# A change to a kernel

A Trainium2 kernel in raw Bass. Each change is traced through the code before it is run; then its result is given, and at the end why.

## The inputs

From the reference program:

~~~python
D_MODEL = 1024
BATCH = 1
SEQ = 256
DEPTH = 1
RET_HEADS = 4
RET_HEAD_DIM = D_MODEL // 2 // RET_HEADS
RET_WIDTH = RET_HEADS * RET_HEAD_DIM
RET_CHUNK = 128
DN_HEADS = 4
DN_HEAD_DIM = D_MODEL // 2 // DN_HEADS
DN_WIDTH = DN_HEADS * DN_HEAD_DIM
DN_CHUNK = 64
CONV_WIDTH = 4
ROPE_THETA = 10000.0
N_GROUPS = 4
EXPERTS_PER_GROUP = 8
N_EXPERTS = N_GROUPS * EXPERTS_PER_GROUP
TOP_K = 2
D_EXPERT = D_MODEL // 2
N_MOD = 6
NORM_EPS = 1e-6
IN_COLS = 4 * RET_WIDTH + 4 * DN_WIDTH + 2 * DN_HEADS
N_MIXERS = 4
EPS = 1e-6
POOL_WINDOWS = (2, 4, 8, 16)
POOL_GROUP = D_MODEL // len(POOL_WINDOWS)
S5_GROUP = 16
S5_GROUPS = D_MODEL // S5_GROUP
S5_STATE = 64
S5_DT_MIN = 1e-3
S5_DT_MAX = 1e-1
LRU_WIDTH = D_MODEL
LRU_BLOCKS = 4
LRU_BLOCK = LRU_WIDTH // LRU_BLOCKS
LRU_CONV = 4
LRU_C = 8.0
SB_HEADS = 16
SB_HEAD_DIM = D_MODEL // SB_HEADS
SB_Q_BLOCK = 128
FFN_HIDDEN = 2816
FFN_CONV = 3
_drawn_inputs = setup_inputs
def setup_inputs(seed=0):
    out = dict(first_inputs(seed))
    for name, value in second_inputs(seed + 1).items():
        if name != "x":
            out[name + "_2"] = value
    return out
def setup_inputs(seed=0):
    import zlib
    import numpy as np
    out = dict(_drawn_inputs(seed))
    spreads = {}
    factors = {'norm1_w': 3.449,
     'dn_norm_w': 4.595,
     'norm2_w': 3.37,
     'b_group': 23.52,
     'b_expert': 4.678,
     'final_norm_w': 102.77,
     'norm_mix_g_2': 74.585,
     'norm_ffn_g_2': 17.694,
     'pool_b_2': 123.33,
     'ffn_conv_b_2': 34.54}
    for name, (base, spread) in spreads.items():
        noise = np.random.default_rng([zlib.crc32(name.encode()), seed]).standard_normal(out[name].shape)
        drawn = base * np.exp(spread * noise) if base else spread * noise
        out[name] = __import__('jax').numpy.asarray(drawn.astype(out[name].dtype))
    for name, factor in factors.items():
        out[name] = (out[name] * factor).astype(out[name].dtype)
    return out
~~~

## The kernel

This version passes the check below. Parts that the changes do not touch are left out, as marked.

~~~python
from contextlib import ExitStack
import numpy as np
import concourse.bass as bass
from concourse import mybir
ALU = mybir.AluOpType
ACT = mybir.ActivationFunctionType
AX = mybir.AxisListType.X
F32 = mybir.dt.float32
F32R = mybir.dt.float32r
I32 = mybir.dt.int32
U32 = mybir.dt.uint32
R = 4
SLOTS = 64
NBLK = 256 // SLOTS
NE = 32
SPARE = 9999.0
MIDDLE = NE // 2
SMALL_LOADS = 12 * 16
WINDOWS = (2, 4, 8, 16)
class Tally:
    def __init__(self, sem):
        self.sem, self.n, self.at = sem, 0, {}
    def up(self, *name):
        self.n += 1
        if name:
            self.at[name] = self.n
        return self.sem, 1
    def now(self):
        return self.sem, self.n
    def of(self, *name):
        return self.sem, self.at[name]
# ... lines 32 to 39 left out
    def take(self, name, keep):
        while self.turn % 8 in self.kept:
            self.turn += 1
        b = self.turn % 8
        self.turn += 1
        self.count[b] += 1
        self.at[name] = (b, self.count[b])
        if keep:
            self.kept.add(b)
        return b, self.count[b]
class Slots:
    def __init__(self):
        self.count, self.at, self.before, self.inside = {}, {}, {}, {}
    def place(self, name, s, transfers=1):
        self.count[s] = self.count.get(s, 0) + transfers
        self.before[name] = self.inside.get(s)
        self.inside[s] = name
        self.at[name] = (s, self.count[s])
class Route:
    def __init__(self, sem, p, jobs, done, bank_free, banks):
        self.p, self.jobs = p, jobs
        self.mm = done
        self.high_rows, self.low_rows, self.spread_ready = (sem(p + n) for n in ("high_rows", "low_rows", "spread_ready"))
        self.picked, self.silu_done = sem(p + "picked"), sem(p + "silu_done")
        self.bank_free, self.banks = bank_free, banks
    def drained(self, *name):
        b, k = self.banks.at[name]
        return self.bank_free[b], k
def weights_after(i):
    if i == NE - 2:
        return (NE - 1,)
    return (i + 2,) if i + 2 < NE - 1 else ()
def constants():
    p = np.arange(128)
    out = {}
    out["ident"] = np.eye(128)
# ... lines 76 to 84 stand in the diff
        same = (p[:, None] // (2 * b)) == (p[None, :] // (2 * b))
        masks.append(same & ((p[:, None] // b) % 2 == 0) & ((p[None, :] // b) % 2 == 1))
    out["masks"] = np.concatenate(masks, axis=1) * 1.0
# ... lines 88 to 90 left out
    for h in range(4):
        lg = np.log1p(-(2.0 ** (-5.0 - h)))
        dec.append(np.where(rel >= 0, np.exp(lg * np.maximum(rel, 0)), 0.0) * 128.0 ** -0.5)
# ... lines 94 to 98 left out
    out["places"] = np.tile((np.arange(128) % SLOTS)[None], (128, 1))
# ... lines 100 to 102 left out
def late_constants():
# ... lines 104 to 106 left out
    for w in WINDOWS:
# ... lines 108 to 110 left out
        own = np.where((u - (s + 128) >= 0) & (u - (s + 128) < w), 1.0 / w, 0.0) - (u == s + 128)
# ... lines 112 to 119 left out
def program(nc, I, out):
    where, n_const = layout()
    ctx = ExitStack()
    with ctx:
        def sb(name, shape, dt=F32):
            return ctx.enter_context(nc.sbuf_tensor(name, shape, dt))
        def sem(name):
            return ctx.enter_context(nc.semaphore(name))
# ... lines 128 to 134 left out
        X = sb("X", [128, 2, 1024])
        with ExitStack() as room_g:
            gates = room_g.enter_context(nc.sbuf_tensor("gates", [128, 2, 1024], F32))
# ... lines 138 to 141 left out
        S = sb("S", [128, 3250])
        posi = sb("posi", [128, 2], I32)
        row_of, gate_of = sb("row_of", [128, 128]), sb("gate_of", [128, 128])
        flag_i = sb("flag_i", [128, 1], I32)
        room_a = ctx.enter_context(ExitStack())
        def sa(name, shape):
            return room_a.enter_context(nc.sbuf_tensor(name, shape, F32))
        arena = sa("arena", [128, 3, 4096])
        proj = sa("proj", [128, 5, 2, 512])
# ... lines 151 to 153 left out
        with ExitStack() as room_h:
            hT = room_h.enter_context(nc.sbuf_tensor("hT", [128, 8, 256], F32))
        hTr = room_a.enter_context(nc.sbuf_tensor("hT_r", [128, 8, 256], F32R))
        CB = sa("consts2", [128, n_const - 258])
# ... lines 158 to 165 left out
        held_r = nc.dram_tensor("held_r", (128, 1280), F32, kind="Internal").ap()
        PS = [ctx.enter_context(nc.psum_tensor(f"ps{i}", [128, 512], F32)) for i in range(8)]
        def cst(name):
            a, n = where[name]
            return C[:, a:a + n] if a < 258 else CB[:, a - 258:a - 258 + n]
# ... lines 171 to 200 left out
        ident, incl, strict, ones = cst("ident"), cst("incl"), cst("strict"), cst("ones")
        eps, sel, half = cst("eps"), cst("sel"), cst("nhalf")
        masks = cst("masks").rearrange("p (l i) -> p l i", l=7)
# ... lines 204 to 215 left out
        VBT = qkv[:, 8:12, :].rearrange("p a b -> p (a b)").rearrange(by_heads, n=2, h=4)
        SQ = MX[:, :, :].rearrange("p n (a t) -> p (n a) t", t=256)
        WT = proj[:, 0:2, :, :].rearrange("p a n c -> p (a n c)")[:, 0:1536].rearrange("p (h c) -> p h c", h=4)
# ... lines 219 to 226 stand in the diff
        ss, rr = small(16), small(16)
        tms = [[small(8) for _ in range(3)] for _ in range(2)]
        cols, ccol = small(56), small(8)
# ... lines 230 to 249 left out
        def segment(seg, n):
            return proj[:, seg, n, :].rearrange(heads4, h=4)
# ... lines 252 to 258 stand in the diff
        pr, es, es2 = ws(2, 4, 8), ws(2, 8), ws(2, 8)
        m1, oh1, sc_1, m2_1 = ws(2, 1), ws(2, 8), ws(2, 8), ws(2, 1)
# ... lines 261 to 264 left out
        SM, slot, cnt = ws(2, 32), ws(2, 2), ws(1)
        pps, place_of = [ws(2, 32), ws(2, 32)], ws(2, 32)
        Q = [KT[:, i, :] for i in range(4)]
# ... lines 268 to 274 stand in the diff
        HD = [flat_p[0:SLOTS, 3072 + 512 * i:3584 + 512 * i] for i in range(2)]
        HTe = [flat_p[:, 4096 + 256 * i:4352 + 256 * i].rearrange("p (c s) -> p c s", c=4) for i in range(2)]
        SL = [RQ[0:SLOTS, 2 * i:2 * i + 2, :].rearrange("p a b -> p (a b)") for i in range(2)]
        YG = RQ[:, 6:8, :].rearrange("p a b -> p (a b)")
        SPREAD = [RQr[:, 4 + i, :] for i in range(2)]
# ... lines 280 to 294 left out
        mm, vd, ad, gd = (Tally(sem(n)) for n in ("matmuls_done", "vector_done", "scalar_done", "gpsimd_done"))
        bank_free = [sem(f"bank_free{b}") for b in range(8)]
        banks = Banks()
        slots = [ring[:, i, :] for i in range(R)] + [arena[:, i, :] for i in range(3)]
        slot_full = [sem(f"slot_full{s}") for s in range(R + 3)]
        half_full = [sem(f"half_full{s}") for s in range(R + 3)]
        units = Slots()
        HIGH = 3
        for name, s in ((("ada", 0), 0), (("ada", 1), 1), (("ada", 2), 2), (("ada", 3), HIGH), (("dn", 1), R + 1), (("dn", 0), R),
                        (("dn", 2), 0), (("proj", 2), 1), (("proj", 0), 2), (("proj", 1), 0), (("ada", 4), 1), (("ada", 5), 2),
                        (("ada", 6), 0), (("ada", 7), 1), (("proj", 3), 2), (("ada", 10), 0), (("ada", 8), 1), (("ada", 9), 0),
                        (("proj", 4), 2), (("ada", 11), 1), (("wo", 0), 0), (("wo", 1), 1)):
            units.place(name, s)
        units.inside[HIGH] = ("high",)
        phase_a = dict(units.count)
        parts = [(kind, i, half) for kind, i in (("proj", 2), ("proj", 0), ("proj", 1), ("proj", 3), ("proj", 4))
                 for half in range(2)] + [("wo", j, half) for half in range(2) for j in range(2)]
        def part_views(s):
            kind, i, half = parts[s]
            slot, cs = units.at[kind, i][0], slice(2048 * half, 2048 * half + 2048)
            high = ring_r[:, HIGH, 2048 * (s % 2):2048 * (s % 2) + 2048]
# ... lines 316 to 329 stand in the diff
        def filled(name):
            s, k = units.at[name]
            return slot_full[s], 16 * k
        def filled_half(name):
            s, k = units.at[name]
            return half_full[s], 16 * (k - phase_a.get(s, 0))
        def drained(*name):
            b, k = banks.at[name]
            return bank_free[b], k
        (const_in, stacks_in, mods_in, consts2_in, x_in, early_in, small_in, finals_in, ffn_gain_in,
         stored) = (sem(n) for n in ("const_in", "stacks_in", "mods_in", "consts2_in", "x_in", "early_in", "small_in",
                                     "finals_in", "ffn_gain_in", "stored"))
        ada_half = sem("ada_half")
        crep_ready, rows_ready, qk_ready, vn_ready, dn_rows, x1_ready = (
            sem(n) for n in ("crep_ready", "rows_ready", "qk_ready", "vn_ready", "dn_rows", "x1_ready"))
        chosen, places_ready, ffn_rows, split_ready, act_ready = (
            sem(n) for n in ("chosen", "places_ready", "ffn_rows", "split_ready", "act_ready"))
        silu_c, qkv_act, qk_squared, softplus_step, qk_exp, exp_decay, head_sq = (
            sem(n) for n in ("silu_c", "qkv_act", "qk_squared", "softplus_step", "qk_exp", "exp_decay", "head_sq"))
        gate_exp, second_sq, mix_rows, w_high, tap_ready, act_high = (
            sem(n) for n in ("gate_exp", "second_sq", "mix_rows", "w_high", "tap_ready", "act_high"))
        pow_ready, gate_rows, decay_ready, masked_ready, rotated, ret_rows, z_weighted, angles = (
            sem(n) for n in ("pow_ready", "gate_rows", "decay_ready", "masked_ready", "rotated", "ret_rows",
                             "z_weighted", "angles"))
        ab_zeroed, chunk_ready_a, chunk_ready_v = sem("ab_zeroed"), sem("chunk_ready_a"), sem("chunk_ready_v")
        rows_made, gated, router_scaled, h2_rows = (sem(n) for n in ("rows_made", "gated", "router_scaled", "h2_rows"))
        overflow_known, shares_ready = sem("overflow_known"), sem("shares_ready")
        split_high, split_low, rows_high, rows_low, mixed_high, gate2_in = (
            sem(n) for n in ("split_high", "split_low", "rows_high", "rows_low", "mixed_high", "gate2_in"))
        first_sq, third_sq, weighted_half, pool_scaled = (sem(n) for n in ("first_sq", "third_sq", "weighted_half", "pool_scaled"))
        main = Route(sem, "", [(e, 0) for e in range(NE)], mm, bank_free, banks)
        more = Route(sem, "more_", [(e, blk) for e in range(NE) for blk in range(1, NBLK)],
                     Tally(sem("more_matmuls_done")), [sem(f"more_bank_free{b}") for b in range(8)], Banks())
        more_full, more_used = [sem(f"more_full{i}") for i in range(3)], {}
        more_vd = Tally(sem("more_vector_done"))
        spilled, restored = sem("spilled"), sem("restored")
        more_places_ready, more_shares_ready = sem("more_places_ready"), sem("more_shares_ready")
        def tensor_program(pe):
            def take(*name, keep=False):
                b, k = banks.take(name, keep)
                if k > 1:
                    pe.wait_ge(bank_free[b], k - 1)
                return PS[b]
            def turn_over(n):
                b = banks.next()
                if banks.count[b]:
                    pe.wait_ge(bank_free[b], banks.count[b])
                for _ in range(n):
                    pe.matmul(PS[b][:, 0:256], ident, C[:, 0:256], start=True, stop=True)
# ... lines 379 to 410 left out
            def gate_total(j, src):
                ps = take("total", j)
                pe.wait_ge(*drained("ada", j))
                pe.matmul(ps[:, :], sel, src, start=True, stop=True).then_inc(*mm.up("total", j))
# ... lines 415 to 430 left out
            pe.transpose(ps[:, 0:56], stacks[0:56, 0, :], ident[0:56, 0:56]).then_inc(*mm.up("cols"))
# ... lines 432 to 527 left out
            def scores(h):
# ... lines 529 to 536 left out
            def retained(n):
                ps = take("ret", n)
                if n == 0:
# ... lines 540 to 544 left out
                    pe.wait_ge(*drained("proj", 2, 1))
# ... lines 546 to 569 left out
            for n in range(2):
                pe.wait_ge(masked_ready, n + 1)
# ... lines 572 to 574 left out
            for level in range(1, 7):
                L2 = LT[level % 2]
                for n in range(2):
                    pe.wait_ge(masked_ready, 2 * level + n + 1)
# ... lines 579 to 647 left out
            def w_out(n, j, g):
# ... lines 649 to 655 left out
                i = four_chunks(wo[n, j], s, n, 2, final=(g == 1))
                if g:
                    i.then_inc(*mm.up("wo", n, j))
# ... lines 659 to 661 left out
            turn_mixed(1, 0)
            wo = {(n, j): take("wo", n, j, keep=True) for n in range(2) for j in range(2)}
            for j in range(2):
# ... lines 665 to 670 stand in the diff
            def turn_x1(n):
                pe.wait_ge(x1_ready, n + 1)
                for g in range(2):
                    four_turned(("x1_turned", n, g), lambda c: eights(X[:, n, :], 4 * g + c))
            def logits(n):
                ps = take("logits", n)
                if n == 0:
                    pe.wait_ge(router_scaled, 1)
                pe.wait_ge(*drained("x1_turned", n, 0))
                pe.wait_ge(*drained("x1_turned", n, 1))
                for k in range(8):
                    i = pe.matmul(ps[:, 0:36], hT[:, k, tok(n)], WRS[:, k, :], start=(k == 0), stop=(k == 7))
                i.then_inc(*mm.up("logits", n))
# ... lines 684 to 691 left out
                              start=(k == 0), stop=(k == 7))
            i.then_inc(*mm.up("rb"))
            logits(0)
# ... lines 695 to 701 stand in the diff
            pe.matmul(ps[:, 32:64], ones, SM[:, 0, :], start=True, stop=False)
            pe.matmul(ps[:, 32:64], strict, SM[:, 1, :], start=False, stop=True).then_inc(*mm.up("rank"))
            ps = take("sizes")
            pe.matmul(ps[:, 0:32], ones, SM[:, 0, :], start=True, stop=False)
            pe.matmul(ps[:, 0:32], ones, SM[:, 1, :], start=False, stop=True).then_inc(*mm.up("sizes"))
            def places():
                ps = take("places", 0)
                for i in range(4):
                    pe.wait_ge(places_ready, i + 1)
                    pe.matmul(ps[:, 0:NE], Q[i], flat[i // 2][:, i % 2, :], start=(i == 0),
                              stop=(i == 3)).then_inc(*mm.up("places", 0, i))
            def shares():
                ps = take("shares", 0)
                for i in range(4):
                    pe.wait_ge(shares_ready, i + 1)
                    pe.matmul(ps[:, 0:NE], Q[i], flat[i // 2][:, i % 2, :], start=(i == 0),
                              stop=(i == 3)).then_inc(*mm.up("shares", 0, i))
            def more_lists(blk):
                for name, ready in (("places", more_places_ready), ("shares", more_shares_ready)):
# ... lines 721 to 723 left out
                    for i in range(4):
                        pe.wait_ge(ready, 4 * (blk - 1) + i + 1)
                        pe.matmul(PS[b][:, 0:NE], Q[i], flat[i // 2][:, i % 2, :], start=(i == 0),
                                  stop=(i == 3)).then_inc(*more.mm.up(name, blk, i))
            def aside():
# ... lines 729 to 739 stand in the diff
                with pe.If(some > 0):
                    for b in range(8):
# ... lines 742 to 746 left out
                    tensor_experts(pe, more, acc, len(more.jobs), None, None, None, None)
                    for b in range(8):
# ... lines 749 to 759 stand in the diff
            full = (more_full[s], 16 * (i + 1))
            return ring[:, s, :].rearrange("p (a b) -> p a b", b=1024 if kind == "w2" else 512), full, full
        def tensor_experts(pe, E, acc, high, aside, before_first, behind_first, middle):
            def take(*name, keep=False):
                b, k = E.banks.take(name, keep)
                if k > 1:
                    pe.wait_ge(E.bank_free[b], k - 1)
                return PS[b]
            def picks(p):
                if E is main and p == 0:
# ... lines 770 to 779 left out
            def up(i):
                u1, half1, full1 = expert_weights(E, "w1", i)
                u3, half3, full3 = expert_weights(E, "w3", i)
                ps = take("up", i)
                for k in range(8):
                    if k % 4 == 0:
                        pe.wait_ge(*E.drained("pick", i // 2, k // 4))
                        pe.wait_ge(*(half1 if k == 0 else full1))
                    pe.matmul(ps[0:SLOTS, :], XTe[i % 2][:, k, :], u1[:, k, :], start=(k == 0), stop=(k == 7))
                    if k % 4 == 0:
                        pe.wait_ge(*(half3 if k == 0 else full3))
                    t = pe.matmul(ps[64:64 + SLOTS, :], XTe[i % 2][:, k, :], u3[:, k, :], start=(k == 0), stop=(k == 7))
                    if k == 3:
                        t.then_inc(*E.mm.up("up_half", i))
                t.then_inc(*E.mm.up("up", i))
            def turn_h(i):
# ... lines 796 to 798 left out
                for c in range(4):
                    t = pe.transpose(ps[:, c * SLOTS:(c + 1) * SLOTS], src[:, c, :], ident[0:SLOTS, 0:SLOTS])
                t.then_inc(*E.mm.up("turn_h", i))
            def down(i):
                u2, half2, full2 = expert_weights(E, "w2", i)
                ps = take("down", i)
                pe.wait_ge(*E.drained("turn_h", i))
# ... lines 806 to 823 stand in the diff
                for n in range(2):
                    for j in range(2):
                        t = pe.matmul(acc[2 * n + j][:, :], SPREAD[i % 2][:, tok(n)], YB[i % 2][:, j, :], start=False, stop=final)
                        if final:
                            t.then_inc(*mm.up("x2", n, j))
# ... lines 829 to 856 left out
        def tensor_last(pe, take, turn_over):
# ... lines 858 to 861 left out
            pe.wait_ge(*filled(("mixer",)))
# ... lines 863 to 919 left out
            for a in range(2):
                for k in range(8):
                    i = pe.matmul(pss[a][:, 0:256], wl[:, k, a, :], HH[:, k, :], start=False, stop=(k == 7))
                i.then_inc(*mm.up("fin", 0, a))
            for h in range(1, 22):
                wh, wl = in_weights(h)
                for a in range(2):
# ... lines 927 to 931 left out
                    i.then_inc(*mm.up("fin", h, a))
            acc = [take("out", a) for a in range(4)]
# ... lines 934 to 949 left out
        def vector_program(ve):
            pow_at = [0]
            def full(*name):
                ve.wait_ge(*mm.of(*name))
                return PS[banks.at[name][0]]
            def free(*name):
                return bank_free[banks.at[name][0]], 1
# ... lines 957 to 974 left out
            def gate_total(j):
                g = gates[:, j // 6, 512 * (j % 2):512 * (j % 2) + 512]
                ve.tensor_tensor(g, full("total", j)[:, :], g, ALU.add).then_inc(*free("total", j))
# ... lines 978 to 1068 left out
            def scores(h):
                ps = full("scores", h)
                if h == 0:
                    ve.wait_ge(*mm.of("rq", 1, 1))
                ve.tensor_tensor(WT[:, h, 0:256], ps[:, 0:256], dec_r[:, h, :], ALU.mult)
                ve.tensor_tensor(WT[:, h, 256:384], ps[:, 256:384], dec_r[:, h, 0:128],
                                 ALU.mult).then_inc(*free("scores", h))
# ... lines 1076 to 1078 left out
            def head_sums(turn, n, junk):
                ve.wait_ge(head_sq, turn)
                ve.tensor_reduce(ss[:, 4 * n + 4:4 * n + 8], junk, AX, ALU.add).then_inc(*vd.up("head_sum", turn))
# ... lines 1082 to 1087 left out
            for n in range(2):
                ve.wait_ge(masked_ready, n + 1)
# ... lines 1090 to 1162 left out
            mixed_low(1, 1)
            ve.wait_ge(*drained("columns", 4))
            ve.scalar_tensor_tensor(modc[:, 3, :], modc[:, 3, :], 1.0, gain[:, 1, :], ALU.add,
# ... lines 1166 to 1171 stand in the diff
                ve.tensor_tensor(part_[:, j, :], ps[:, :], gates[:, 0, 512 * j:512 * j + 512], ALU.mult).then_inc(*free("wo", n, j))
                ve.wait_ge(*drained("wo", n, j))
                ve.tensor_tensor(X[:, n, 512 * j:512 * j + 512], X[:, n, 512 * j:512 * j + 512], part_[:, j, :],
# ... lines 1175 to 1178 left out
            def copy_x1(n):
                ps = full("x1_turned", n, 1)
                ve.tensor_copy(hT[:, 4:8, tok(n)], ps[:, :].rearrange("p (c t) -> p c t", c=4)).then_inc(*free("x1_turned", n, 1))
# ... lines 1182 to 1190 left out
            for n in range(2):
                ve.scalar_tensor_tensor(L[:, n, :], full("logits", n)[:, 0:36], rr[:, n:n + 1], rb, ALU.mult, ALU.add).then_inc(*free("logits", n))
            ve.wait_ge(*drained("logits", 0))
            ve.wait_ge(*drained("logits", 1))
            def first_max(v, k, rev, m, oh, sc, m2_):
                ve.tensor_reduce(m[:, :, 0], v, AX, ALU.max).then_inc(*vd.up())
# ... lines 1197 to 1201 left out
                ve.tensor_reduce(m2_[:, :, 0], sc, AX, ALU.max).then_inc(*vd.up())
# ... lines 1203 to 1208 left out
            ve.tensor_reduce(es, pr.rearrange("p n g e -> p n e g"), AX, ALU.add).then_inc(*vd.up())
# ... lines 1210 to 1222 left out
            for i in range(2):
                vector_pick(ve, main, i)
# ... lines 1225 to 1227 left out
            ve.tensor_reduce(slot[:, 0, :], pps[0], AX, ALU.add).then_inc(*vd.up())
            ve.wait_ge(*drained("rank"))
            ve.tensor_reduce(slot[:, 1, :], pps[1], AX, ALU.add).then_inc(*vd.up())
            def places():
                ve.wait_ge(*vd.now())
                for i in range(4):
# ... lines 1234 to 1239 stand in the diff
            def of_block(to, blk):
                return to[:, :].rearrange("p (e b) -> p e b", b=NBLK)[:, :, blk]
            def share_masks():
                ve.wait_ge(*vd.now())
                for i in range(4):
                    k, n = i // 2, i % 2
                    ve.wait_ge(*mm.of("places", 0, i))
                    ve.tensor_scalar(Q[i], cst("places"), slot[:, k, n:n + 1], gate[:, k, n:n + 1], ALU.is_equal,
                                     ALU.mult).then_inc(shares_ready, 1)
            def shares():
                ve.wait_ge(*mm.of("shares", 0, 3))
                ve.tensor_copy(of_block(gate_of, 0), PS[banks.at["shares", 0][0]][:, 0:NE]).then_inc(*free("shares", 0))
            def more_lists(blk):
                ve.wait_ge(*(more_vd.now() if blk > 1 else vd.now()))
                ve.tensor_scalar(slot, slot, -float(SLOTS), None, ALU.add).then_inc(*more_vd.up())
                ve.wait_ge(*more_vd.now())
                for i in range(4):
                    k, n = i // 2, i % 2
                    ve.wait_ge(*(more.mm.of("shares", blk - 1, i) if blk > 1 else mm.of("shares", 0, i)))
                    ve.tensor_scalar(Q[i], cst("places"), slot[:, k, n:n + 1], cst("ids")[:, i:i + 1], ALU.is_equal,
                                     ALU.mult).then_inc(more_places_ready, 1)
                ve.wait_ge(*more.mm.of("places", blk, 3))
                b = more.banks.at["places", blk][0]
                ve.tensor_scalar(of_block(row_of, blk), PS[b][:, 0:NE], SPARE, None, ALU.add).then_inc(more.bank_free[b], 1)
                for i in range(4):
                    k, n = i // 2, i % 2
                    ve.tensor_scalar(Q[i], cst("places"), slot[:, k, n:n + 1], gate[:, k, n:n + 1], ALU.is_equal,
                                     ALU.mult).then_inc(more_shares_ready, 1)
                ve.wait_ge(*more.mm.of("shares", blk, 3))
# ... lines 1269 to 1275 stand in the diff
                ve.tensor_tensor(e2, m2, m1, ALU.subtract).then_inc(*vd.up("e2"))
                ve.wait_ge(gate_exp, 2)
                ve.tensor_reduce(zs[:, :, 0], eg, AX, ALU.add).then_inc(*vd.up())
# ... lines 1279 to 1284 left out
                ve.wait_ge(*vd.now())
                ve.tensor_tensor(gate[:, 1, :], gate[:, 0, :], e2[:, :, 0], ALU.mult).then_inc(*vd.up())
# ... lines 1287 to 1300 stand in the diff
                ve.wait_ge(finals_in, 48)
                ve.tensor_tensor(v_pb, v_pb, v_psc, ALU.mult).then_inc(*vd.up("bias_scaled"))
            def middle():
                ve.wait_ge(overflow_known, 1)
                some = ve.value_load(flag_i[0:1, 0:1], min_val=0, max_val=1)
                with ve.If(some > 0):
# ... lines 1307 to 1309 left out
                    ve.wait_ge(*more.drained("shares", NBLK - 1))
# ... lines 1311 to 1322 left out
        def vector_experts(ve, E, end, aside, places, gate_values, behind_first, middle):
            def full(*name):
                ve.wait_ge(*E.mm.of(*name))
                return PS[E.banks.at[name][0]]
            def free(*name):
                return E.bank_free[E.banks.at[name][0]], 1
            def up(i):
                ps = full("up", i)
                ve.wait_ge(E.silu_done, i + 1)
                if i > 1:
                    ve.wait_ge(*E.mm.of("turn_h", i - 2))
                ve.tensor_tensor(HD[i % 2], SL[i % 2], ps[64:64 + SLOTS, :], ALU.mult).then_inc(*free("up", i))
            def turn_h(i):
                ps = full("turn_h", i)
                if i > 1:
                    ve.wait_ge(*E.mm.of("down", i - 2))
                ve.tensor_copy(HTe[i % 2], ps[:, 0:4 * SLOTS].rearrange("p (c s) -> p c s", c=4)).then_inc(*free("turn_h", i))
            def gated_rows(i):
# ... lines 1341 to 1343 left out
                ve.tensor_scalar(SPREAD[i % 2], rows, row_of[:, col:col + 1], None, ALU.is_equal).then_inc(E.spread_ready, 1)
# ... lines 1345 to 1347 left out
                ve.scalar_tensor_tensor(YG, ps[:, :], gate_of[:, col:col + 1], g2x, ALU.mult, ALU.mult).then_inc(*free("down", i))
            def low_part(i):
                for j in range(2):
                    own, other = slice(64 * j, 64 * j + 64), slice(64 - 64 * j, 128 - 64 * j)
# ... lines 1352 to 1382 left out
        def pool_weights(ve, g):
            w = slots[units.at["mixer",][0]][:, 2048 + 512 * g:2560 + 512 * g].rearrange("p (c d) -> p c d", c=2)
            if g == 0:
                ve.wait_ge(*filled(("mixer",)))
            ve.tensor_tensor(w, w, v_psc[:, 256 * g:256 * g + 256].unsqueeze(1).to_broadcast([128, 2, 256]),
                             ALU.mult).then_inc(pool_scaled, 1)
        def vector_last(ve, full, free, newton):
            def weighted(n):
                h0 = col_range(0)
                ve.tensor_tensor(V[n][:, h0], full("x2", n, 0)[:, :], v_fin[:, h0], ALU.mult).then_inc(weighted_half, 1)
            def weighted_rest(n):
                h1, ps = col_range(1), full("x2", n, 1)
                ve.wait_ge(first_sq, n + 1)
                ve.tensor_tensor(V[n][:, h1], ps[:, :], v_fin[:, h1], ALU.mult).then_inc(*free("x2", n, 1))
            def mean_squares(n):
                m, t = pair_m[n], tms[n][2][:, 0:1]
                ve.wait_ge(first_sq, n + 1)
                ve.wait_ge(*drained("x2", n, 0))
# ... lines 1401 to 1505 left out
        def scalar_program(ac):
            def full(*name):
                ac.wait_ge(*mm.of(*name))
                return PS[banks.at[name][0]]
            def free(*name):
                return bank_free[banks.at[name][0]], 1
# ... lines 1512 to 1551 left out
            def higher(s):
                kind, i, _ = parts[s]
# ... lines 1554 to 1593 left out
            def project(seg, n):
                ac.activation(proj[:, seg, n, :], full("proj", seg, n)[:, :],
                              ACT.Silu if seg > 2 else ACT.Copy).then_inc(*free("proj", seg, n))
# ... lines 1597 to 1602 left out
            def turn_rotated(seg):
                for n in range(2):
                    ps = full("rq", seg, n)
                    ac.copy(RQ[:, 4 * seg:4 * seg + 4, tok(n)], v4(ps)).then_inc(*free("rq", seg, n))
# ... lines 1607 to 1677 left out
            row_squares("x1_sq", 0, src=X[:, 0, :], junk=MX[:, 0, :], to=ss[:, 0:1])
            for n in range(2):
                ps = full("x1_turned", n, 0)
                ac.copy(hT[:, 0:4, tok(n)], ps[:, :].rearrange("p (c t) -> p c t", c=4)).then_inc(*free("x1_turned", n, 0))
            ac.wait_ge(x1_ready, 2)
            row_squares("x1_sq", 1, src=X[:, 1, :], junk=MX[:, 1, :], to=ss[:, 1:2])
            ac.wait_ge(*vd.of("rr"))
# ... lines 1685 to 1691 stand in the diff
            ac.wait_ge(*drained("columns", 3))
            scalar_rows(ac, main, 0)
            ac.wait_ge(*vd.of("eg"))
            ac.activation(eg, eg, ACT.Exp).then_inc(gate_exp, 1)
# ... lines 1696 to 1702 stand in the diff
                some = ac.value_load(flag_i[0:1, 0:1], min_val=0, max_val=1)
                with ac.If(some > 0):
                    ac.wait_ge(spilled, 64)
# ... lines 1706 to 1708 left out
            scalar_experts(ac, main, NE, aside, middle)
# ... lines 1710 to 1719 left out
        def scalar_experts(ac, E, end, aside, middle):
            def up(i):
                ac.wait_ge(*E.mm.of("up", i))
                ps = PS[E.banks.at["up", i][0]]
                if i > 1:
                    ac.wait_ge(*E.drained("up", i - 2))
                ac.activation(SL[i % 2], ps[0:SLOTS, :], ACT.Silu).then_inc(E.silu_done, 1)
            def high(i):
                if i > 1:
                    ac.wait_ge(*E.mm.of("combine", i - 2))
                ac.wait_ge(*E.drained("down", i))
                for j in range(2):
                    own = slice(64 * j, 64 * j + 64)
                    ac.copy(YB[i % 2][own, j, :], YG[own, :]).then_inc(E.high_rows, 1)
# ... lines 1734 to 1749 left out
        def scalar_last(ac, full, free, row_squares):
            def squares(n):
# ... lines 1752 to 1754 left out
                ac.activation(MX[:, n, col_range(0)], full("x2", n, 0)[:, :], ACT.Square,
                              accum_out=ss[:, 2 * n:2 * n + 1]).then_inc(*free("x2", n, 0))
                ac.wait_ge(*drained("x2", n, 0))
                ac.wait_ge(*drained("x2", n, 1))
# ... lines 1759 to 1771 left out
            ac.wait_ge(*mm.of("x2", 1, 1))
# ... lines 1773 to 1775 left out
            for c in range(1, 8, 2):
                ac.activation(hT[:, c, :], full("mix", c)[:, 0:256], ACT.Copy, scale=fcol[:, 176 + c:177 + c]).then_inc(*free("mix", c))
# ... lines 1778 to 1795 left out
            def silu_gate(h):
                y1 = TH[:, 2 * (h % 4) + 1, :]
                ac.wait_ge(*drained("fin", h, 1))
# ... lines 1799 to 1815 left out
            for a in range(4):
                n, js = a // 2, col_range(a % 2)
                ac.wait_ge(*vd.of("out", a))
                ac.dma_start(o_r[:, n, js], X[:, n, js]).then_inc(stored, 16)
            ac.wait_ge(stored, 64)
        def gpsimd_program(po):
# ... lines 1822 to 1836 left out
            po.wait_ge(*vd.of("gates"))
# ... lines 1838 to 1845 left out
            for n in range(2):
                po.wait_ge(exp_decay, n + 2)
                po.tensor_tensor(DEC[:, n], DEC[:, n], mid(incl, 4), ALU.mult).then_inc(decay_ready, 1)
            def masked(level):
                for n in range(2):
# ... lines 1851 to 1856 left out
                    po.tensor_tensor(LT[level % 2][:, n], AT[:, n], mid(masks[:, level, :], 4), ALU.mult).then_inc(masked_ready, 1)
            def rotate(seg, n):
                pv = proj[:, seg, n, :].rearrange("p (h a f) -> p h a f", h=4, a=2)
                x1, x2 = pv[:, :, 0, :], pv[:, :, 1, :]
# ... lines 1861 to 1865 left out
                po.wait_ge(*drained("proj", seg, n))
# ... lines 1867 to 1870 left out
                po.tensor_tensor(x2, rt[2], rt[3], ALU.add).then_inc(rotated, 1)
            def retained(turn, n):
                head_power(turn, n)
                po.wait_ge(*vd.of("head_scaled", turn))
                po.wait_ge(*drained("proj", 3, n))
                po.tensor_tensor(mixed(n, 0), OR[n], segment(3, n), ALU.mult).then_inc(ret_rows, 1)
            def weight_z(n):
                po.wait_ge(*drained("proj", 4, n))
# ... lines 1879 to 1889 left out
            for n in range(2):
                po.tensor_scalar(ang[:, n, :], cst("freq"), posf[:, n:n + 1], None, ALU.mult).then_inc(*gd.up())
# ... lines 1892 to 1918 left out
            weight_z(1)
            head_power(3, 0)
# ... lines 1921 to 1927 stand in the diff
        def gpsimd_last(po):
            def root(y, m):
# ... lines 1930 to 1936 left out
            for h in range(22):
                y0, y1 = TH[:, 2 * (h % 4), :], TH[:, 2 * (h % 4) + 1, :]
                po.wait_ge(*ad.of("silu", h))
                po.wait_ge(*drained("fin", h, 0))
                po.tensor_tensor(y0, y0, y1, ALU.mult).then_inc(gated, 1)
        def sync_program(sp):
            def used(name):
                if name == ("high",):
                    return mm.of("wo", 1, 1)
                kind, i = name
# ... lines 1947 to 1955 left out
            def used_half(name):
                kind = name[0]
# ... lines 1958 to 1960 left out
            def load(name, src):
                s, _ = units.at[name]
                if units.before[name]:
                    sp.wait_ge(*used(units.before[name]))
# ... lines 1965 to 1989 left out
            sp.dma_start(alog, I["a_log"][0, :].partition_broadcast(128)).then_inc(early_in, 16)
            sp.dma_start(dtb, I["dt_bias"][0, :].partition_broadcast(128)).then_inc(early_in, 16)
            sp.dma_start(CB[:, :], I["consts"][:, 258:n_const]).then_inc(consts2_in, 16)
# ... lines 1993 to 2006 left out
            load_in("proj", 2, 1024)
            load_in("proj", 0, 0)
            load_in("proj", 1, 512)
# ... lines 2010 to 2013 left out
            load_in("proj", 3, 1536)
            load_ada(10)
# ... lines 2016 to 2024 stand in the diff
                return w[e].rearrange("(p c) n -> p c n", c=c)
            def load_halves(*names):
                for half in range(2):
                    for name in names:
                        s, _ = units.at[name]
                        src = expert(*name)
                        a, inner = src.shape[1] // 2, src.shape[2]
                        dst = slots[s].rearrange("p (a b) -> p a b", b=inner)
                        old = units.before[name]
                        if old is None or old[0] == "dn":
                            sp.wait_ge(*mm.of("o1"))
                            sp.wait_ge(*vd.of("head_sum", 4))
                            sp.wait_ge(ret_rows, 2)
                        else:
                            sp.wait_ge(*(used(old) if half else used_half(old)))
                        if half:
                            sp.dma_start(dst[:, a:, :], src[:, a:, :]).then_inc(slot_full[s], 16)
                        else:
                            sp.dma_start(dst[:, 0:a, :], src[:, 0:a, :]).then_inc(half_full[s], 16)
            load_halves(("w1", 0))
# ... lines 2045 to 2054 stand in the diff
            some = sp.value_load(flag_i[0:1, 0:1], min_val=0, max_val=1)
            with sp.If(some > 0):
                sp.wait_ge(*mm.of("down", MIDDLE - 1))
                N = len(more.jobs)
                sp.wait_ge(main.spread_ready, MIDDLE)
                sp.wait_ge(main.low_rows, 2 * MIDDLE)
                sp.wait_ge(*main.drained("up", MIDDLE))
                for g in range(2):
                    sp.wait_ge(*main.drained("pick", MIDDLE // 2, g))
                aside = [(held_r[:, 0:1024], MXr[:, (MIDDLE - 1) % 2, :].bitcast(F32)), (held_r[:, 1024:1280], SPREAD[(MIDDLE - 1) % 2].bitcast(F32)),
# ... lines 2065 to 2069 left out
                def load_more(s, i):
                    kind = ("w1", "w3", "w2")[s]
                    src = expert(kind, more.jobs[i][0])
                    if i:
                        sp.wait_ge(*more.mm.of("down" if kind == "w2" else "up", i - 1))
# ... lines 2075 to 2093 left out
            sp.wait_ge(*used(units.before["mixer",]))
            sp.dma_start(slots[s][:, 0:1536], I["late"]).then_inc(slot_full[s], 16)
            sp.dma_start(slots[s][:, 2048:4096].rearrange("p (a b) -> p a b", b=256),
                         I["pool_w_2"][0].rearrange("g (c p) d -> p (g c) d", p=128)).then_inc(slot_full[s], 16)
# ... lines 2098 to 2106 left out
            for u in range(11):
                s, _ = units.at["fin", u]
                dst = slots[s].rearrange("p (c a n) -> p c a n", c=8, a=2)
                wait_before(("fin", u))
# ... lines 2111 to 2165 left out
~~~

## The check

Each version is built for the chip and then run in the instruction-level simulator with its race detector on. The run must end, and the outputs must be finite and agree with the reference within bounds. A version can fail by a data race, a semaphore race, a deadlock, NaN or inf, wrong values, a read of memory that it has not written, or a refusal by the build. The simulator fills memory that was never written with NaN and refuses most reads of bytes that still belong to an earlier tile.

## Change 1, to the kernel above

~~~diff
--- before.py
+++ after.py
@@ -76,9 +76,9 @@
     out["sel"] = np.repeat((p[:, None] % 32 == 0) * 1.0, 128, axis=1)
     out["nhalf"] = np.full((128, 1), -0.5)
     out["eps"] = np.full((128, 1), 1e-6)
-    out["incl"] = (p[:, None] <= p[None, :]) * 1.0
     out["strict"] = (p[:, None] < p[None, :]) * 1.0
     out["ones"] = np.ones((128, 128))
+    out["incl"] = (p[:, None] <= p[None, :]) * 1.0
     masks = []
     for level in range(7):
         b = 1 << level
@@ -219,8 +219,12 @@
         part = [part_[:, n, :] for n in range(2)]
         by_eights = part_[:, :, :].rearrange("k a b -> k (a b)").rearrange("k (c p) -> k c p", c=8)
         row_high = [v.rearrange("p (k t) -> p k t", k=4) for v in (vrow_r[:, :], gates_r[:, 1, :])]
+        first_at = where["incl"][0] - 258
+        w2_first = [CB[:, first_at:first_at + 1024], CB[:, first_at + 1024:first_at + 2048], gates[:, 1, :],
+                    hT[:, 0:4, :].rearrange("p a b -> p (a b)")]
         late_part = [RQ[:, 4 + 2 * n:6 + 2 * n, :].rearrange("p a b -> p (a b)") for n in range(2)]
-        g2x = hT[:, 0:2, :].rearrange("p a b -> p (a b)")
+        flat_p = proj[:, :, :, :].rearrange("p a b c -> p (a b c)")
+        bias2, g2x = flat_p[:, 1536:2048], flat_p[:, 4608:5120]
         dnw, alog, dtb, rb = small(128), small(4), small(4), small(36)
         b_mod = small(48).rearrange("p (s c) -> p s c", s=6)
         gain = small(16).rearrange("p (a c) -> p a c", a=2)
@@ -252,7 +256,6 @@
         WRS = S[:, angles_at:angles_at + 288].rearrange("p (c n) -> p c n", c=8)
         pick = hT[:, 4:6, :].rearrange("p a b -> p (a b)")[:, 0:4 * SLOTS].rearrange("p (n e s) -> p n e s", e=2, n=2)
         v_ffn, v_fin, v_psc, v_pb = gates[:, 1, :], room, gates[:, 0, :], vrow[:, :]
-        flat_p = proj[:, :, :, :].rearrange("p a b c -> p (a b c)")
         L = ws(2, 36)
         lg = L[:, :, 0:4]
         gm, ohg, sc_g, m2_g = ws(2, 1), ws(2, 4), ws(2, 4), ws(2, 1)
@@ -268,7 +271,7 @@
         gate = small(4).rearrange("p (k n) -> p k n", k=2)
         eg, zs, e2, den = ws(2, 4), ws(2, 1), ws(2, 1), ws(2, 1)
         fcol = small(192)
-        rows = cst("masks")[:, 128:384]
+        rows = hT[:, 5, :]
         XR = flat_p[:, 0:2048].rearrange("p (n d) -> p n d", n=2)
         XT2 = flat_p[:, 2048:3072].rearrange("p (e c s) -> p e c s", e=2, c=8)
         XTe = [flat_p[:, 2048 + 512 * i:2560 + 512 * i].rearrange("p (c s) -> p c s", c=8) for i in range(2)]
@@ -316,14 +319,16 @@
             return ring[:, slot, cs], high, ring_r[:, slot, cs]
         moe_order = [("w1", 0), ("w3", 0), ("w1", 1), ("w3", 1)]
         for i in range(NE):
-            moe_order += [("w2", i)]
+            if i:
+                moe_order += [("w2", i)]
             for k in weights_after(i):
                 moe_order += [("w1", k), ("w3", k)]
         for i, name in enumerate(moe_order):
             units.place(name, (2, 4, 5, 6, 0, 1, 3)[i % 7])
-        units.place(("mixer",), 1, 2)
+        units.place(("mixer",), 0, 2)
         for i, name in enumerate([("fin", u) for u in range(11)] + [("fout", u) for u in range(6)]):
-            units.place(name, (3, 2, 0, 1)[i % R], 2 if name[0] == "fin" else 1)
+            units.place(name, (1, 3, 2, 0)[i % R], 2 if name[0] == "fin" else 1)
+        first_a, first_b = sem("first_down_a"), sem("first_down_b")
         def unit(name, inner):
             s, _ = units.at[name]
             return slots[s].rearrange("p (a b) -> p a b", b=inner)
@@ -665,6 +670,8 @@
                 for n in range(2):
                     w_out(n, j, 0)
             turn_mixed(0, 1)
+            gate_total(10, late_part[0])
+            gate_total(11, late_part[1])
             w_out(0, 0, 1)
             w_out(0, 1, 1)
             turn_mixed(1, 1)
@@ -695,7 +702,11 @@
             turn_over(2)
             turn_x1(1)
             logits(1)
-            turn_over(10)
+            acc = []
+            for n in range(2):
+                for j in range(2):
+                    acc.append(take("x2", n, j, keep=True))
+                    pe.matmul(acc[-1][:, :], ident, X[:, n, 512 * j:512 * j + 512], start=True, stop=False)
             ps = take("rank")
             pe.wait_ge(chosen, 1)
             pe.matmul(ps[:, 0:32], strict, SM[:, 0, :], start=True, stop=True)
@@ -729,11 +740,6 @@
                 ps = take("fcol")
                 pe.transpose(ps[:, 0:96], stacks[0:96, 1, :], ident[0:96, 0:96])
                 pe.transpose(ps[:, 96:192], stacks[0:96, 2, :], ident[0:96, 0:96]).then_inc(*mm.up("fcol"))
-            def behind_first():
-                shares()
-                gate_total(10, late_part[0])
-                gate_total(11, late_part[1])
-            acc = []
             def middle():
                 pe.wait_ge(overflow_known, 1)
                 some = pe.value_load(flag_i[0:1, 0:1], min_val=0, max_val=1)
@@ -749,11 +755,13 @@
                         if more.banks.count[b]:
                             pe.wait_ge(more.bank_free[b], more.banks.count[b])
                     pe.wait_ge(restored, 64)
-            tensor_experts(pe, main, acc, NE, aside, places, behind_first, middle)
+            tensor_experts(pe, main, acc, NE, aside, places, shares, middle)
             turn_over(11)
             banks.kept.clear()
             tensor_last(pe, take, turn_over)
         def expert_weights(E, kind, i):
+            if E is main and kind == "w2" and i == 0:
+                return w2_first, (first_a, 16), (first_b, 32)
             if E is main:
                 return unit((kind, i), 1024 if kind == "w2" else 512), filled_half((kind, i)), filled((kind, i))
             s = ("w1", "w3", "w2").index(kind)
@@ -806,18 +814,14 @@
                 for k in range(4):
                     if k % 2 == 0:
                         pe.wait_ge(*(half2 if k == 0 else full2))
-                    pe.matmul(ps[0:SLOTS, :], HTe[i % 2][:, k, :], u2[:, k, 0:512], start=(k == 0), stop=(k == 3))
-                    t = pe.matmul(ps[64:64 + SLOTS, :], HTe[i % 2][:, k, :], u2[:, k, 512:1024],
+                    w = u2[k] if E is main and i == 0 else u2[:, k, :]
+                    pe.matmul(ps[0:SLOTS, :], HTe[i % 2][:, k, :], w[:, 0:512], start=(k == 0), stop=(k == 3))
+                    t = pe.matmul(ps[64:64 + SLOTS, :], HTe[i % 2][:, k, :], w[:, 512:1024],
                                   start=(k == 0), stop=(k == 3))
                     if k == 1:
                         t.then_inc(*E.mm.up("down_half", i))
                 t.then_inc(*E.mm.up("down", i))
             def combine(i):
-                if not acc:
-                    for n in range(2):
-                        for j in range(2):
-                            acc.append(take("x2", n, j, keep=True))
-                            pe.matmul(acc[-1][:, :], ident, X[:, n, 512 * j:512 * j + 512], start=True, stop=False)
                 pe.wait_ge(E.spread_ready, i + 1)
                 pe.wait_ge(E.low_rows, 2 * i + 2)
                 final = E is main and i == NE - 1
@@ -1166,6 +1170,10 @@
                                     ALU.mult).then_inc(*vd.up("scale2"))
             ve.wait_ge(*vd.now())
             ve.tensor_tensor(WRS, WR[:, :, :], modc[:, 3, :].unsqueeze(2).to_broadcast([128, 8, 36]), ALU.mult).then_inc(router_scaled, 1)
+            ve.wait_ge(gate2_in, 32)
+            for i in range(2):
+                own = slice(64 * i, 64 * i + 64)
+                ve.tensor_tensor(g2x[own, :], full("total", 10 + i)[own, :], bias2[own, :], ALU.add).then_inc(*free("total", 10 + i))
             def residual(n, j):
                 ps = full("wo", n, j)
                 ve.wait_ge(*vd.now())
@@ -1234,6 +1242,7 @@
                     k, n = i // 2, i % 2
                     ve.tensor_scalar(Q[i], cst("places"), slot[:, k, n:n + 1], cst("ids")[:, i:i + 1], ALU.is_equal,
                                      ALU.mult).then_inc(places_ready, 1)
+                ve.tensor_reduce(cnt, full("sizes")[:, 0:32], AX, ALU.max).then_inc(*free("sizes"))
                 ve.wait_ge(*mm.of("places", 0, 3))
                 ps = PS[banks.at["places", 0][0]]
                 ve.tensor_scalar(of_block(row_of, 0), ps[:, 0:NE], SPARE, None, ALU.add).then_inc(*free("places", 0))
@@ -1269,7 +1278,6 @@
                 b = more.banks.at["shares", blk][0]
                 ve.tensor_copy(of_block(gate_of, blk), PS[b][:, 0:NE]).then_inc(more.bank_free[b], 1)
             def gate_values():
-                ve.tensor_reduce(cnt, full("sizes")[:, 0:32], AX, ALU.max).then_inc(*free("sizes"))
                 ve.wait_ge(*drained("sizes"))
                 ve.tensor_scalar(flag_i[:, :], cnt, SLOTS + 0.5, None, ALU.is_gt).then_inc(overflow_known, 1)
                 ve.tensor_tensor(eg, lg, bc(gm, 2, 4), ALU.subtract).then_inc(*vd.up("eg"))
@@ -1287,14 +1295,9 @@
                 share_masks()
             def behind_first():
                 shares()
-                ve.wait_ge(gate2_in, 16)
-                gate_total(10)
-                gate_total(11)
+                ve.wait_ge(*drained("shares", 0))
                 ve.wait_ge(*drained("total", 10))
                 ve.wait_ge(*drained("total", 11))
-                for i in range(2):
-                    ve.tensor_copy(g2x[64 * i:64 * i + 64, :], gates[64 * i:64 * i + 64, 1, 512 * i:512 * i + 512]).then_inc(*vd.up("g2x"))
-                ve.wait_ge(*vd.of("g2x"))
                 ve.wait_ge(rows_made, 4)
             def aside():
                 ve.tensor_copy(fcol, full("fcol")[:, 0:192]).then_inc(*free("fcol"))
@@ -1685,7 +1688,6 @@
             for n in range(2):
                 ac.activation(XR[:, n, :].rearrange("t (c p) -> t c p", c=8), X[:, n, :].rearrange("t (p c) -> t c p", c=8),
                               ACT.Copy, scale=rr[:, n:n + 1]).then_inc(h2_rows, 1)
-            ac.dma_start(gates[:, 1, :], I["b_ada"][0, 5120:6144].partition_broadcast(128)).then_inc(gate2_in, 16)
             ac.dma_start(v_fin, I["final_norm_w"].partition_broadcast(128)).then_inc(finals_in, 16)
             ac.dma_start(v_psc, I["pool_scale_2"][0, :].partition_broadcast(128)).then_inc(finals_in, 16)
             ac.dma_start(v_pb, I["pool_b_2"][0, :].partition_broadcast(128)).then_inc(finals_in, 16)
@@ -1696,7 +1698,7 @@
             ac.wait_ge(*vd.of("e2"))
             ac.activation(e2, e2, ACT.Exp).then_inc(gate_exp, 1)
             def aside():
-                ac.wait_ge(*vd.of("g2x"))
+                ac.wait_ge(*mm.of("down", 0))
                 ac.dma_start(v_ffn, I["norm_ffn_g_2"][0, :].partition_broadcast(128)).then_inc(ffn_gain_in, 16)
             def middle():
                 ac.wait_ge(overflow_known, 1)
@@ -1921,7 +1923,7 @@
             head_power(4, 1)
             row_power("x1_sq", 0, n=0)
             row_power("x1_sq", 1, n=1)
-            po.wait_ge(*mm.of("x1_turned", 1, 1))
+            po.wait_ge(*mm.of("logits", 1))
             for j in range(4):
                 po.tensor_scalar(rows[:, 64 * j:64 * j + 64], cst("places")[:, 0:64], 64.0 * j, None, ALU.add).then_inc(rows_made, 1)
             gpsimd_last(po)
@@ -2016,9 +2018,17 @@
             load_ada(8)
             load_ada(9)
             load_in("proj", 4, 3584)
+            sp.wait_ge(*mm.of("rq", 1, 1))
+            for i in range(2):
+                sp.dma_start(bias2[64 * i:64 * i + 64, :],
+                             I["b_ada"][0, 5120 + 512 * i:5632 + 512 * i].partition_broadcast(64)).then_inc(gate2_in, 16)
             load_ada(11)
             load(("wo", 0), w_out[:, :, 0:512])
             load(("wo", 1), w_out[:, :, 512:1024])
+            w2_src = I["w2"][0][0].rearrange("(p c) n -> p c n", c=4)
+            sp.wait_ge(masked_ready, 14)
+            sp.wait_ge(*drained("scores", 3))
+            sp.dma_start(CB[:, first_at:first_at + 2048].rearrange("p (a b) -> p a b", b=1024), w2_src[:, 0:2, :]).then_inc(first_a, 16)
             chunks = {"w1": (I["w1"][0], 8), "w3": (I["w3"][0], 8), "w2": (I["w2"][0], 4)}
             def expert(kind, e):
                 w, c = chunks[kind]
@@ -2045,10 +2055,19 @@
             load_halves(("w3", 0))
             load_halves(("w1", 1), ("w3", 1))
             def load_rest(i):
-                load_halves(("w2", i))
+                if i:
+                    load_halves(("w2", i))
                 for k in weights_after(i):
                     load_halves(("w1", k), ("w3", k))
-            for i in range(MIDDLE - 1):
+            load_rest(0)
+            load_halves(("w2", 1))
+            sp.wait_ge(*mm.of("wo", 1, 1))
+            sp.dma_start(w2_first[2], w2_src[:, 2, :]).then_inc(first_b, 16)
+            sp.wait_ge(*mm.of("logits", 1))
+            sp.dma_start(w2_first[3], w2_src[:, 3, :]).then_inc(first_b, 16)
+            for k in weights_after(1):
+                load_halves(("w1", k), ("w3", k))
+            for i in range(2, MIDDLE - 1):
                 load_rest(i)
             load_halves(("w2", MIDDLE - 1))
             sp.wait_ge(overflow_known, 1)
~~~

### Trace

1. The hunks, in order.
- constants: `incl` moves behind `ones`; `first_at` starts there in `CB`.
- New `w2_first`: two 1024-column pieces of `CB`, `gates[:, 1, :]`, `hT[:, 0:4, :]`.
- `g2x` moves from `hT[:, 0:2, :]` to `flat_p[:, 4608:5120]`; new `bias2 = flat_p[:, 1536:2048]`.
- `rows` moves from the masks to `hT[:, 5, :]`.
- `("w2", 0)` leaves `moe_order`; the mixer goes to slot 0, fin/fout to `(1, 3, 2, 0)`; new semaphores `first_a`, `first_b`.
- PE: `gate_total(10/11)` move before `w_out(0, 0, 1)`; four kept `x2` banks open before `rank`; `down(0)` reads `w2_first`.
- DVE: `g2x` is added straight from the total banks and `bias2`; the `cnt` reduce moves into `places`; `behind_first` changes its waits.
- ACT: the `gates[:, 1]` bias DMA goes; `aside` waits on `mm "down", 0`.
- Pool: `rows` waits on `logits 1`.
- SP: `bias2` loads, four first-`w2` chunks, reordered loads.

2. Ring slots. The order had 96 names and has 95. The last names are `w2 29`, `w1 31`, `w3 31`, `w2 30`, `w2 31`. Before, indices 91..95 are 0..4 mod 7: slots 2, 4, 5, 6, 0. After, indices 90..94 are 6, 0, 1, 2, 3: slots 3, 2, 4, 5, 6. Old age order of the ring slots was 1 (89), 3 (90), 2 (91), 0 (95), matching mixer 1 and `(3, 2, 0, 1)`. New: 0 (88), 1 (89), 3 (90), 2 (91), matching mixer 0 and `(1, 3, 2, 0)`. The constants agree.

3. SP issue order against slot order. Indices: 0..3 are `w1 0, w3 0, w1 1, w3 1` (slots 2, 4, 5, 6); 4, 5 are `w1 2, w3 2` (0, 1); 6 is `w2 1` (3, after `("high",)`); 7, 8 are `w1 3, w3 3` (2, 4). SP issues `load_rest(0)`, `w2 1`, two `first_b` DMAs, then `weights_after(1)`. Does a wait close a cycle? `wo 1,1` and `logits 1` come before any expert on PE; `w1 3` waits on `up 0`, which needs only earlier loads. No cycle here.

4. `first_a` and `first_b`. `first_a` carries one DMA, waited at 16 for k = 0; k = 0, 1 read the `CB` pieces. `first_b` carries two DMAs, waited at 32 for k = 2. The Trainium skill, "DMA: Bandwidth & Descriptors", warns that a partial count on a shared semaphore proves nothing; 32 is the full count. `gate2_in` likewise has two DMAs and is waited at 32.

5. `CB` overwrite. From `incl`: 128 columns, masks 896, then `dec` (4 × 256 by `dec_r[:, h, 0:256]`) gives 2048 if `dec` follows the masks; the layout lines are left out. `strict` and `ones` now lie before the range. Readers: Pool reads `incl` then masks, ending at `masked_ready` 14 = 7 levels × 2; `dec_r` is read in `scores`, closed by `drained("scores", 3)`. PE readers of `incl` are in lines left out.

6. `bias2` is `proj[1, 1]`. `WT` is `proj[:, 0:2]` flattened, columns 0:1536, so it ends where `bias2` begins. The old content is read by `rq 1,1`, and `sp.wait_ge(*mm.of("rq", 1, 1))` guards it. `XR` (0:2048) later covers `bias2`; ACT writes it after `vd "rr"`, behind `x1_ready` and `drained("wo", ...)`, later DVE increments than the add.

7. `g2x` at 4608:5120 is `proj[4, 1]`, the second half of segment 4 (4096:5120). `HTe` spans 4096:4608, no overlap. Who uses `proj[4, 1]` at the new, early write? `weight_z(n)` waits `drained("proj", 4, n)` and, by the semaphore `z_weighted`, weights it on Pool; its body and the consumer are left out. The add stands after `mixed_low(1, 1)` in the DVE program, the last step of the mix rows, which depend on the gated values. `mixed_low` must wait on a high part produced from the finished mix, so the reads of segment 4 are plausibly upstream; the deciding lines are left out.

8. Early `gate_total(10/11)` on PE. Four `wo` banks are kept, four turn. PE order: `turn_mixed(0, 1)`, totals 10, 11, `w_out(0, ·, 1)`, `turn_mixed(1, 1)`. DVE frees the totals only after `mixed_low(1, 1)`. Does `turn_mixed(1, 1)` need a total's bank? The four free banks rotate: `turn_mixed(0, 1)` takes one or two, totals two. With one bank per call (`w_out(n, j, g)` uses `four_chunks`, so `(n, g)` is four chunks, one bank): A = (0,1), B, C = totals, D = (1,1). Even with two takes per call it gets A and B, and the totals hold C and D. No total bank is needed before `mixed_low(1, 1)`. The next takes, `x1_turned`, follow `x1_ready`, after the add. `drained("ada", 10/11)` is waited in `gate_total`; `late_part` lives in `RQ[:, 4:8]`, read earlier than before, which removes pressure from `SPREAD` and `YG`.

9. The add's operands: one PSUM input, one SBUF input, all on partitions `own` (0 or 64). Legal; `sel` repeats over all 128 columns, so both halves hold the total. Value: total plus `b_ada` slice, as before. The readers of `gates[:, 1]` as gate no longer exist.

10. `gates[:, 1, :]` receives chunk 2 after `wo 1,1`. `row_high[1]` is `gates_r[:, 1, :]`, read by the `w_out` matmuls; the PSUM page of the Trainium skill states matmuls complete in program order, so the last increment covers them. `v_ffn` overwrites it after `mm "down", 0`, which follows every read of chunk 2.

11. `hT[:, 0:4]` receives chunk 3 after `logits 1`, the last printed PE read of `hT`. `mix` copies come far later.

12. `rows = hT[:, 5, :]` against `pick = hT[:, 4:6]` flattened, columns `0:4*SLOTS` = 0:256, which is `hT[:, 4, :]` only. No overlap. Pool writes after `logits 1`, which read k = 5; DVE reads after `rows_made` 4.

13. Kept `x2` banks, opened early. `X` is final by `x1_ready` 2, waited in `turn_x1(1)`. Four banks turn: rank A, sizes B, then picks and places. DVE order: `vector_pick` 0, 1, slot reduces, `places`. Sizes was freed in `gate_values`; it is now freed in `places` before the wait on `places 0,3`. Does PE reach `places` without B? Takes after sizes: places and pick banks, C, D, A, then B. B's release needs only the Q writes, which need rank, not picks. PE blocks at worst until that release, so no cycle. The `fcol` bank and the pipeline order of `tensor_experts` are left out; the steady state already ran on four banks.

14. Removed waits. `vd.of("g2x")` is replaced by `drained("total", ...)`, tied to the adds. `drained("shares", 0)` orders `gate_of` before `gated_rows`. `drained("sizes")` still orders `cnt` before `flag_i`.

15. Weighing. No printed line shows a certain fault. The riskiest access is the early write of `g2x` over `proj[4, 1]`, closed only by its place after `mixed_low(1, 1)`; next is the `CB` overwrite, closed by `sp.wait_ge(masked_ready, 14)` and `drained("scores", 3)`. A race there or a bank deadlock in the prologue remains possible. The forecast is a pass.

Verdict before the run: it passes the check (chance of passing: 62 in 100).

### Result

The version passed the check. It also gave the right result on a Trainium2 chip.

## Why change 1 passed

A near version failed with a data race:

~~~text
RaceCondition: Single-core race (core 0)
READ(gate_of) without proper synchronization with prior op WRITE(gate_of) which is DVE instruction #272, but this READ is only synchronized with DVE instructions through #271.
Prior Instruction I-10780 : DVE TensorCopy wait:S[matmuls_done]>=163 out=[dt.float32@gate_of_set:[[128, 128], [4, 32]]] in=[dt.float32@ps0_set:[[512, 128], [1, 32]]]  update:S[bank_free0]++1
[cut]
~~~

From that version to this one:

~~~diff
--- before.py
+++ after.py
@@ -1296,4 +1296,5 @@
             def behind_first():
                 shares()
+                ve.wait_ge(*drained("shares", 0))
                 ve.wait_ge(*drained("total", 10))
                 ve.wait_ge(*drained("total", 11))
~~~

The weakest place was the DVE read of `gate_of`. `shares()` writes it with `ve.tensor_copy(of_block(gate_of, 0), ...).then_inc(*free("shares", 0))`, and `gated_rows` reads `gate_of[:, col:col + 1]` as a per-partition scalar on the same engine. Before the change, `ve.wait_ge(*vd.of("g2x"))` waited for DVE copies issued after that write. The change removed those copies and moved the totals ahead of the `residual` steps, so `drained("total", 10)` and `drained("total", 11)` now name DVE instructions older than `shares()`. The line `ve.wait_ge(*drained("shares", 0))` restores the order.

The near version lacks only that line. Its message names the write: I-10780, a TensorCopy of 32 columns at step 4 (`NBLK` = 4) into `gate_of`, which increments `bank_free0`. The write is DVE #272 and the read is synchronized only through #271. The read is cut from the message; it is likely the `scalar_tensor_tensor` into `YG`.

The rule comes from the message and from the Trainium skill, "VectorE: DVE Perf Modes": program order on DVE does not make a read after a write safe, and a semaphore does. That page also measured one intervening DVE instruction removing the stale read. The near version on a chip: not run.

The trace in hindsight. Step 14 decided it by naming `drained("shares", 0)` as the order of `gate_of` before `gated_rows`. Step 15 still ranked `g2x` and the `CB` overwrite as the riskiest accesses and omitted this one. Step 7 places `g2x` at `proj[4, 1]`; recounted, 4·1024 + 512 = 4608, so it stands. Step 2 is false in the order of the last names: `weights_after(29)` is empty and `weights_after(30)` gives 31, so the order is `w2 29`, `w2 30`, `w1 31`, `w3 31`, `w2 31`; its counts and slots stand. Steps 5, 7, 8 and 13 rested on left-out lines: the layout behind the masks, the readers of segment 4, banks per `turn_mixed`, the expert prologue. The pass settles those doubts: no race over `CB` or `proj[4, 1]`, no bank deadlock.

To carry over. When a change removes or moves earlier a block that ended in a wait on the engine's own semaphore, list the same-engine writes that the wait also covered, and check that each is still ordered before its first read, for example by an explicit drain or a wait on an increment attached to that write or to a later engine instruction of that engine (not a nop).
